# A change to a kernel

A Trainium2 kernel in Tile. Each change is traced through the code before it is run; then its result is given, and at the end why.

## The inputs

From the reference program:

~~~python
D_MODEL = 1024
BATCH = 1
SEQ = 512
DEPTH = 2
GRID_W = 64
CTX_LEN = 256
N_MIXERS = 2
N_ATTN_LAYERS = (DEPTH + N_MIXERS - 1) // N_MIXERS
N_RET_LAYERS = DEPTH // N_MIXERS
HEAD_DIM = 64
N_HEADS = D_MODEL // HEAD_DIM
N_KV_HEADS = N_HEADS // 4
GQA_GROUP = N_HEADS // N_KV_HEADS
WINDOW = 128
ATTN_BLOCK = 128
ATTN_PROJ = (N_HEADS + 2 * N_KV_HEADS) * HEAD_DIM
RET_HEADS = D_MODEL // 256
RET_QK_DIM = D_MODEL // RET_HEADS
RET_V_DIM = 2 * D_MODEL // RET_HEADS
RET_VWIDTH = 2 * D_MODEL
RET_CHUNK = 128
RET_PROJ = 2 * D_MODEL + 2 * RET_VWIDTH
D_FF = -(-8 * D_MODEL // (3 * 256)) * 256
ROPE_BASE = 10000.0
EPS = 1e-6
NEG_INF = -1e30
kernel_name = 'hybrid_swa_sink_retention_dit'
_drawn_inputs = setup_inputs
def setup_inputs(seed: int = 0) -> dict:
    key = jax.random.key(seed)
    ks = jax.random.split(key, 19)
    f32 = jnp.float32
    def nrm(k, shape, scale):
        return jax.random.normal(k, shape, f32) * scale
    gamma = 1.0 - 2.0 ** (-5.0 - np.arange(RET_HEADS))
    decay_init = jnp.asarray(np.log(gamma / (1.0 - gamma)), dtype=f32)
    return {
        'x': nrm(ks[0], (BATCH, SEQ, D_MODEL), 1.0),
        'c': nrm(ks[1], (BATCH, D_MODEL), 1.0),
        'ctx': nrm(ks[2], (BATCH, CTX_LEN, D_MODEL), 1.0),
        'c_ctx': nrm(ks[3], (D_MODEL,), 1.0),
        'ada_w': nrm(ks[4], (DEPTH, D_MODEL, 6 * D_MODEL), 0.5 * D_MODEL ** -0.5),
        'ada_b': nrm(ks[5], (DEPTH, 6 * D_MODEL), 0.02),
        'norm1_g': 1.0 + nrm(ks[6], (DEPTH, D_MODEL), 0.02),
        'norm2_g': 1.0 + nrm(ks[7], (DEPTH, D_MODEL), 0.02),
        'ffn_w_in': nrm(ks[8], (DEPTH, D_MODEL, 2 * D_FF), D_MODEL ** -0.5),
        'ffn_w_out': nrm(ks[9], (DEPTH, D_FF, D_MODEL), D_FF ** -0.5),
        'attn_w_qkv': nrm(ks[10], (N_ATTN_LAYERS, D_MODEL, ATTN_PROJ), D_MODEL ** -0.5),
        'attn_q_norm': 1.0 + nrm(ks[11], (N_ATTN_LAYERS, HEAD_DIM), 0.02),
        'attn_k_norm': 1.0 + nrm(ks[12], (N_ATTN_LAYERS, HEAD_DIM), 0.02),
        'attn_sink': nrm(ks[13], (N_ATTN_LAYERS, N_HEADS), 0.5),
        'attn_w_o': nrm(ks[14], (N_ATTN_LAYERS, N_HEADS * HEAD_DIM, D_MODEL), (N_HEADS * HEAD_DIM) ** -0.5),
        'ret_w_qkvg': nrm(ks[15], (N_RET_LAYERS, D_MODEL, RET_PROJ), D_MODEL ** -0.5),
        'ret_decay_logit': decay_init[None, None, :] + nrm(ks[16], (N_RET_LAYERS, 2, RET_HEADS), 0.01),
        'ret_gn_g': 1.0 + nrm(ks[17], (N_RET_LAYERS, RET_VWIDTH), 0.02),
        'ret_w_o': nrm(ks[18], (N_RET_LAYERS, RET_VWIDTH, D_MODEL), RET_VWIDTH ** -0.5),
    }
def setup_inputs(seed=0):
    import zlib
    import numpy as np
    out = dict(_drawn_inputs(seed))
    spreads = {}
    factors = {'norm1_g': 7.681,
     'norm2_g': 6.412,
     'attn_q_norm': 8.0,
     'attn_k_norm': 8.0,
     'attn_sink': 8.0,
     'ret_gn_g': 8.0}
    for name, (base, spread) in spreads.items():
        noise = np.random.default_rng([zlib.crc32(name.encode()), seed]).standard_normal(out[name].shape)
        drawn = base * np.exp(spread * noise) if base else spread * noise
        out[name] = jnp.asarray(drawn.astype(out[name].dtype))
    for name, factor in factors.items():
        out[name] = (out[name] * factor).astype(out[name].dtype)
    return out
~~~

## The kernel

This version passes the check below. Parts that the changes do not touch are left out, as marked.

~~~python
import math
from contextlib import ExitStack
import concourse.bass as bass
import concourse.tile as tile
from concourse import mybir
from concourse._compat import with_exitstack
F32 = mybir.dt.float32
F32R = mybir.dt.float32r
BF16 = mybir.dt.bfloat16
AF = mybir.ActivationFunctionType
ALU = mybir.AluOpType
P = 128
D = 1024
KT = D // P
SX = 512
SC = 256
HD = 64
NH = 16
NKV = 4
# ... lines 20 to 25 stand in the diff
WO_ADA = [(0, d) for d in range(8)]
SPLIT_AT = (2, 4)
HALVES = (slice(0, 256), slice(256, 512))
C_ADAB = 0
# ... lines 30 to 37 left out
N_SMALL = C_C + 16
NM = 7
# ... lines 40 to 46 stand in the diff
    NTOK = (SX, SC)
    grid = ctx.enter_context(tc.tile_pool(name="grid", bufs=1, side="right"))
    nc.vector.memset(grid.tile([P, 56], F32, name="off_grid"), 0.0)
    cp = ctx.enter_context(tc.tile_pool(name="cp", bufs=1, reuse_waits="tile"))
    rp = ctx.enter_context(tc.tile_pool(name="rp", bufs=1, reuse_waits="tile"))
    psJ = ctx.enter_context(tc.tile_pool(name="psJ", bufs=1, reuse_waits="tile", space=PSUM))
    def T(pool, cols, tag, bufs, dt=F32):
        return pool.tile([P, cols], dt, tag=tag, bufs=bufs, name=tag)
    def pj(n=512):
        return T(psJ, 512, "pj", 2)[:, :n]
# ... lines 57 to 60 left out
    ones = cp.tile([P, P], F32, name="ones_sb")
    nc.gpsimd.memset(ones, 1.0)
    eps = sm_t[:, C_EPS:C_EPS + 1]
# ... lines 64 to 69 stand in the diff
    nc.vector.tensor_scalar(qk_gain[:, 0:1], sm_t[:, C_QG:C_QG + 1], -0.25, None, op0=mult)
    nc.vector.tensor_scalar(qk_gain[:, 1:2], sm_t[:, C_KG:C_KG + 1], -2.0, None, op0=mult)
    nsink = cp.tile([P, NH], F32, name="nsink")
# ... lines 73 to 75 left out
    def after(ins, others):
        for o in others:
            tc.add_manual_dep(ins.ins, o.ins.name, order, reason="table set turn")
    def ln_exp_turn():
        pre = nc.scalar.preload_act_table_set("natural_log_exp_and_others")
        after(pre, turn["silu"])
        turn.update(pre=pre, lnexp=[], silu=[])
    def lnexp(*args, **kw):
        ins = nc.scalar.activation(*args, **kw)
# ... lines 85 to 88 left out
        ins = nc.scalar.activation(out_, in_, AF.Silu)
        after(ins, turn["silu"][:1] or turn["lnexp"])
        turn["silu"].append(ins)
    def fold_gain(l, s, which, d0=0, d1=8):
        g0 = (2 * l + which) * 8
        nc.vector.scalar_tensor_tensor(acol[l, s, which][:, d0:d1], mods[l, s][:, 3 * which + 1, d0:d1], 1.0,
                                       gm2[:, g0 + d0:g0 + d1], add, mult)
    wpos, wsel, ring = [0], [0], []
    def w_raw(pool=None, bufs=2):
        raw = T(pool or rp, 1024, "wraw", bufs)
        nc.sync.dma_start(raw, wst[wpos[0]])
        wpos[0] += 1
        return raw
    def w_parts(pool, own=2):
        bufs = own
        if ring:
            pool, bufs = ring[wsel[0] % len(ring)], 2
        elif wsel[0] % (2 + own) < 2:
            pool, bufs = rp, 2
        wsel[0] += 1
        return T(pool, 1024, "whi", bufs, F32R), T(pool, 1024, "wlo", bufs, F32R)
    def next_w(pool, own=2, raw=None, behind=(), late=()):
        raw = raw or w_raw()
        w = w_parts(pool, own)
        after(split(raw, *w, behind), late)
        return w
    def mm3(o, w, x, first, last):
        whi, wlo = w
        xhi, xlo = x
        nc.tensor.matmul(o, whi, xhi, start=first, stop=False)
        nc.tensor.matmul(o, wlo, xhi, start=False, stop=False)
        return nc.tensor.matmul(o, whi, xlo, start=False, stop=last)
# ... lines 121 to 123 left out
    def project_pair(ws, hs, os, between=None, at=2):
# ... lines 125 to 129 left out
    def split(t, hi, lo, behind=()):
        after(nc.scalar.copy(hi, t), behind)
        return nc.vector.tensor_tensor(lo, t, hi, op=sub)
    def load_stream(s, engines=(nc.sync, nc.sync)):
        res = []
# ... lines 135 to 148 left out
    def t_sq(n):
        return T(rp, 512, "sq", 2)[:, :n]
    def t_hn(n):
        return T(rp, 512, "hn", 2)[:, :n]
    def t_y(s):
        return T(rp, NTOK[s], f"y{s}", 1)
    def neg_half_rstd(y, z, tot, count, behind=()):
        after(lnexp(y, tot, AF.Ln, scale=1.0 / count, bias=eps), behind)
        lnexp(y, y, AF.Exp, scale=-0.5)
        ins = nc.scalar.activation(z, y, AF.Square, scale=0.5 / math.sqrt(count))
# ... lines 159 to 161 left out
    ssq = [None, None]
    def add_square(s, k, t, c=slice(None), eng=nc.vector, tmp=t_sq, fresh=True):
        if k == 0:
            if fresh:
                ssq[s] = t_y(s)
            return nc.scalar.activation(ssq[s][:, c], t[:, c], AF.Square)
        sq = tmp(NTOK[s])[:, c]
        ins = nc.scalar.activation(sq, t[:, c], AF.Square)
        eng.tensor_tensor(ssq[s][:, c], ssq[s][:, c], sq, op=add)
        return ins
    def rms(s, c=slice(None), bank=pj, behind=()):
        y = ssq[s][:, c]
        n = y.shape[1]
        tot = bank()[:, :n]
        after(nc.tensor.matmul(tot, ones, y, start=True, stop=True), behind)
        return neg_half_rstd(y, t_sq(n), tot, D)
    hpool = [None, None]
    def t_h(s):
        return T(hpool[s] or hpool[0], 512, ("h", "hc")[s], (16, 8)[s], F32R)
    def off_grid(pool, cols):
        nc.gpsimd.memset(T(pool, cols, "off%d" % cols, 1), 0.0)
    def h_tiles(s):
        hi = t_h(s)
# ... lines 185 to 187 left out
    def modulate(l, s, which, k, res, h, c=slice(None), t=None, behind=()):
# ... lines 189 to 192 left out
        hi, lo = h[0][:, c], h[1][:, c]
        b = mods[l, s][:, 3 * which, k:k + 1]
        nc.scalar.activation(hi, t, AF.Identity, bias=b)
# ... lines 196 to 202 left out
    def gated_add(s, l, part, d, o, res):
        return nc.vector.scalar_tensor_tensor(res[d], o, mods[l, s][:, part, d:d + 1], res[d], mult, add)
    def cond_rows(pool):
        cr = T(pool, 2048, "crow", 1)
        nc.sync.dma_start(cr, crow.broadcast_to([P, 2048]))
        for i in range(2):
            silu(cr[:, i * 1024:(i + 1) * 1024], cr[:, i * 1024:(i + 1) * 1024])
        return cr
    def ada_tile(l, part, d, streams, cr, behind, room):
        j = part * 8 + d
        w, res = T(room, 1024, "adaw", 1 if l else 3), []
# ... lines 214 to 221 left out
    A = ExitStack()
    psA = A.enter_context(tc.tile_pool(name="psA", bufs=1, reuse_waits="tile", space=PSUM))
    hpool[0] = A.enter_context(tc.tile_pool(name="hA", bufs=1, reuse_waits="tile", side="right"))
# ... lines 225 to 242 left out
    def ada_unit(u, w, bank=pT, ccol=ccol):
        part, d0 = u // 2, u % 2 * 4
# ... lines 245 to 249 left out
        rows = t_sq(P)
# ... lines 251 to 274 left out
        rows = t_sq(256)
# ... lines 276 to 281 left out
        bias = sm_t[:, C_ADAB:C_ADAB + 16].rearrange("p (f d) -> p f d", f=2)[:, :, 2 * q:2 * q + 2]
# ... lines 283 to 290 left out
    akv = AK.enter_context(tc.tile_pool(name="akv", bufs=1, reuse_waits="tile"))
    psS = ExitStack()
    ps_v = psS.enter_context(tc.tile_pool(name="psS", bufs=1, reuse_waits="tile", space=PSUM))
    St = ExitStack()
    st_p = St.enter_context(tc.tile_pool(name="st", bufs=1, reuse_waits="tile"))
    h = [[], []]
    raw = []
# ... lines 298 to 335 left out
    def squares0(s, ks=range(KT)):
# ... lines 337 to 342 left out
        rms(s, bank=pT)
    def hidden0(s, *ks, between=()):
        y, ts = ssq[s], []
# ... lines 346 to 359 left out
        ks = (2 * q, 2 * q + 1)
        turns = [(j, i, k) for k in ks for j in range(2) for i in range(2)] + [(j, 2, k) for j in range(2) for k in ks]
# ... lines 362 to 369 left out
        first = None
# ... lines 371 to 443 left out
        for i, (hi, lo) in enumerate(q0_rows):
# ... lines 445 to 460 left out
    ap = At.enter_context(tc.tile_pool(name="ap", bufs=1, reuse_waits="tile"))
    kx, kc = {}, {}
    off_grid(ap, 16)
    def key_parts(e, src, tag="k", bufs=8):
# ... lines 465 to 469 left out
        src = src[64 * e:64 * e + 64, :]
# ... lines 471 to 477 left out
    def make_q(j, rows=None):
# ... lines 479 to 567 left out
    psA2 = At.enter_context(tc.tile_pool(name="psA2", bufs=1, reuse_waits="tile", space=PSUM))
# ... lines 569 to 572 left out
    class Block:
# ... lines 574 to 636 left out
        def output(self):
# ... lines 638 to 640 left out
            for i, r in enumerate(self.factors if self.plain else ()):
                e, c = i % 2, slice(i // 2 * P, i // 2 * P + P)
                ins = nc.tensor.matmul(factor[64 * e:64 * e + 64, c], r.broadcast_to([P, 64]), ident, start=True, stop=True)
                tc.add_manual_dep(ins.ins, self.last.ins.name, run_dep, reason="value products in one run")
# ... lines 645 to 647 left out
            for ki, (t, tt) in enumerate(zip(self.keys, self.tt)):
                vg = vt[t][:, g * HD:(g + 1) * HD]
                f, l = ki == 0, ki == len(self.keys) - 1
                for e in range(2):
                    ins = nc.tensor.matmul(O[64 * e:64 * e + 64, :], vg, tt[:, 256 * e:256 * e + 256], start=f, stop=l)
                    if f:
                        tc.add_manual_dep(ins.ins, self.last.ins.name, run_dep, reason="value products in one run")
# ... lines 655 to 682 left out
    def splits_o(g, s, bp):
        def head(e):
            def go(behind):
                src = o_raw[g, s, bp][:, e * 256:e * 256 + 256]
                if o_t[s][2 * g + e] is None:
                    o_t[s][2 * g + e] = h_tiles(s)
                hi, lo = o_t[s][2 * g + e]
                cs = slice(bp * 256, bp * 256 + 256)
# ... lines 691 to 696 stand in the diff
    key_factor(2)
    for e in range(2):
# ... lines 699 to 701 left out
    t1 = cp.tile([P, 8], F32, name="lg_t1")
    t2 = cp.tile([P, 8], F32, name="lg_t2")
    t3 = cp.tile([P, 8], F32, name="lg_t3")
    after(nc.scalar.activation(t1, dec, AF.Abs), [turn["pre"], mask_end])
    lnexp(t1, t1, AF.Exp, scale=-1.0)
    nc.vector.tensor_scalar(t2, t1, 2.0, None, op0=add)
    nc.vector.reciprocal(t2, t2)
    nc.vector.tensor_tensor(t1, t1, t2, op=mult)
    nc.vector.tensor_tensor(t2, t1, t1, op=mult)
# ... lines 711 to 715 left out
    nc.vector.tensor_scalar(t1, dec, 0.0, None, op0=ALU.min)
# ... lines 717 to 727 left out
        ins = gated_add(1, 0, 2, d, o, cres)
# ... lines 729 to 732 left out
    late = [context[0], latent[0], context[1], latent[1], latent[2], latent[3]]
    parts_o = [p for sb in ((0, 0, 0), (0, 1, 0), (1, 1, 0), (2, 1, 0), (0, 0, 1), (1, 0, 0), (1, 0, 1),
                            (2, 0, 0), (2, 0, 1)) for p in splits_o(*sb)]
    PARTS_AT = {(2, 4): 2, (2, 5): 3, (3, 0): 3, (3, 1): 2, (3, 2): 2, (3, 3): 2, (3, 4): 2, (3, 5): 2}
    for g in range(NKV):
# ... lines 738 to 743 stand in the diff
                    piece()
            if (g, i) >= SPLIT_AT:
                first = len(parts_o) == 18
                for _ in range(PARTS_AT[g, i]):
                    parts_o.pop(0)([copy])
                if first:
                    wo0 = wpos[0]
                    cres = load_stream(1)
# ... lines 752 to 756 left out
    xr = load_stream(0)
    At.close()
    AK.close()
# ... lines 760 to 766 stand in the diff
    wsel[0] = 2
    ada_wo = [(part, d) for part in (3, 4) for d in range(4, KT)]
    for d4 in range(0, KT, 4):
        wpos[0] = wo0 + max(d4, 2)
        w = [next_w(wo_p) if d > 1 else wo_w[d] for d in range(d4, d4 + 4)]
        if d4 == 0:
            cr = cond_rows(wo_p)
# ... lines 774 to 788 left out
    def product(o, a, b, c0, first):
        for k in range(4):
            ws = slice(c0 + k * P, c0 + (k + 1) * P)
            (whi, wlo), (xhi, xlo) = (t[:, ws] for t in b), a(k)
            for i, (p, r) in enumerate(((whi, xhi), (wlo, xhi), (whi, xlo))):
                nc.tensor.matmul(o, p, r, start=first and k + i == 0, stop=k == 3 and i == 2,
                                 skip_group_check=not first)
    def quarter_sums(g, u, behind=(), later=()):
        l_, r_ = slice(0, 512), slice(512, 1024)
# ... lines 798 to 803 left out
    F = ExitStack()
    psF = F.enter_context(tc.tile_pool(name="psF", bufs=1, reuse_waits="tile", space=PSUM))
    Q = ExitStack()
    hq = Q.enter_context(tc.tile_pool(name="hq", bufs=1, reuse_waits="tile", side="right"))
    fp = F.enter_context(tc.tile_pool(name="fp", bufs=1, reuse_waits="tile"))
# ... lines 809 to 816 stand in the diff
        h1 = THIRDS[0]
        for k in range(KT):
            t, b, (hi, lo) = tm[k], mods[0, 0][:, 3, k:k + 1], A[k, 0]
            nc.vector.scalar_tensor_tensor(t[:, 0:SX], xr[k], acol[0, 0, 1][:, k:k + 1], ssq[0], mult, mult)
            ins = nc.scalar.activation(hi, t[:, h1], AF.Identity, bias=b)
            end = nc.vector.scalar_tensor_tensor(lo, t[:, h1], b, hi, add, sub)
# ... lines 823 to 825 left out
        rms(1, behind=behind)
# ... lines 827 to 837 left out
    park = T(fp, 2048, "crow", 1)
    def token_sums():
        h1, h2 = THIRDS
        for k in range(4):
# ... lines 842 to 851 stand in the diff
    def last_sum():
        for k in range(4):
            S[4, k] = parts(quarter())
            split(park[:, k * 384:(k + 1) * 384], *S[4, k])
# ... lines 856 to 873 stand in the diff
        return o
    def gate_half(w, i):
        t = t_hn(384)
# ... lines 877 to 889 stand in the diff
            t = t_sq(384)
            silu(t, X)
            finish_half(a, i, t, Y)
            if i == 0:
# ... lines 894 to 926 stand in the diff
        nc.vector.tensor_tensor(c11, c11, X, op=add)
# ... lines 928 to 989 stand in the diff
            more = T(fp, 2048, "crow", 1)
            w += [more[:, i * 512:(i + 1) * 512] for i in range(4)]
        for k in range(KT):
            nc.sync.dma_start(w[k], adaN[u, k // 2][:, k % 2 * 512:k % 2 * 512 + 512])
# ... lines 994 to 1044 stand in the diff
    qw = R.enter_context(tc.tile_pool(name="qw", bufs=1, reuse_waits="tile"))
    qa = R.enter_context(tc.tile_pool(name="qa", bufs=1, reuse_waits="tile"))
    qp = R.enter_context(tc.tile_pool(name="qp", bufs=1, reuse_waits="tile"))
    W4 = lambda n: T(psR, 512, n, 2)
# ... lines 1049 to 1058 stand in the diff
        nc.sync.dma_start(raw, wst[i])
        return raw
    def add_chunk(raw, i):
        nc.gpsimd.dma_start(raw, wst[i], accum_op=add)
    def split_chunk(raw, behind=()):
# ... lines 1064 to 1070 stand in the diff
        def of(n):
            if isinstance(n, int):
                return lambda k: [a[:, HALVES[n % 2 if n < 3 else n == 3]] for a in sums[2 * k + (n in (2, 3))]]
            return lambda k: first(4 * (n[1] == "2") + k, int(n[0]) - 1)
        return of
    def token_sums(hm, part, sh2, sums, behind=(), ops=(add, sub)):
        q1, q2 = HALVES
        shift = mods[1, 0][:, part]
        plus, minus = ops
        nc.vector.tensor_tensor(sh2[:, 0:4], shift[:, 0:4], shift[:, 4:8], op=plus)
        for k in range(4):
            t1, t2 = hm[k], hm[k + 4]
# ... lines 1083 to 1086 left out
            nc.vector.scalar_tensor_tensor(t2[:, q1], t2[:, q1], shift[:, k + 4:k + 5], t1[:, q1], add, minus)
            other_sums.append((t2, *sums[2 * k]))
        return mid
# ... lines 1090 to 1110 stand in the diff
        neg_half_rstd(ssq[1], t_sq(SC), ctx_sum[0], D, behind)
        h, last = norm_mod(1, 1, 0, cres)
        h_ctx.extend(h)
        return last
    def context_half(i):
        return lambda k: h_ctx[4 * i + k]
    def product_q(o, a, w, first):
        for k in range(4):
            xhi, xlo = a(k)
            for e in range(2):
                ws = slice(k * 256 + e * P, k * 256 + e * P + P)
# ... lines 1122 to 1125 left out
    def product_v(os, a, w, first, tiles=(0, 1), by_k=False):
# ... lines 1127 to 1134 left out
    def rope_pair(o, cos1, sin1, behind=()):
        res = []
# ... lines 1137 to 1145 left out
    def strips(hd, behind=()):
# ... lines 1147 to 1158 left out
        sums = []
# ... lines 1160 to 1173 left out
    def values_first(w, by_k=False):
        Y = [W4("Z"), W4("Z")]
        ins = product_v(Y, quarter_of("11"), w, True, by_k=by_k)
        vt = [T(rp, 512, "res", 12) for _ in range(4)]
        for t in range(2):
            nc.scalar.copy(vt[t], Y[t])
        return w, Y, vt, ins
    def context_values(w):
# ... lines 1182 to 1193 stand in the diff
        def other_values():
            b21 = [split_chunk(chunk(bv + i)) for i in (2, 3)]
            Xv = [W4("X"), W4("X")]
# ... lines 1197 to 1212 left out
        Y, X, kc = W4("Y"), W4("X"), W4("X")
# ... lines 1214 to 1238 left out
        w1 = split_chunk(r11)
        first = [] if hd else [last_split[0]]
        for ins in later:
# ... lines 1242 to 1288 left out
        gate = [T(qa, 512, "gate", 4) for _ in range(4)]
# ... lines 1290 to 1343 left out
        w1 = []
# ... lines 1345 to 1350 left out
        last = hd == RH - 1
# ... lines 1352 to 1365 left out
        lnexp(r, var, AF.Ln, bias=eps)
# ... lines 1367 to 1381 left out
        tps, turns = [], []
# ... lines 1383 to 1435 left out
        hM, hW, hX = (ctx.enter_context(tc.tile_pool(name=n, bufs=1, reuse_waits="tile", side="right"))
                      for n in ("hM", "hW", "hX"))
        ahead = []
        def first_weights(room, behind=()):
# ... lines 1440 to 1446 left out
        hm = [T(hM, 512, "hm", 8) for _ in range(KT)]
# ... lines 1448 to 1452 left out
        def second_norm(k, c, behind=()):
# ... lines 1454 to 1478 left out
        norm_end.append(rms(0, HALVES[0], behind=behind))
# ... lines 1480 to 1482 left out
    F = ExitStack()
    psF = F.enter_context(tc.tile_pool(name="psF", bufs=1, reuse_waits="tile", space=PSUM))
    fa = F.enter_context(tc.tile_pool(name="fa", bufs=1, reuse_waits="tile"))
    fp = F.enter_context(tc.tile_pool(name="fp", bufs=1, reuse_waits="tile"))
    ring += [rp, rp, hW, hW, fp, fp]
    wsel[0] = 4
# ... lines 1489 to 1492 left out
    def new_act():
        return T(fa, 512, "ax", 10, F32R), T(fa, 512, "ax", 10, F32R)
# ... lines 1495 to 1499 left out
        first_mult.append(nc.vector.tensor_tensor(t, t, uo, op=mult))
        first_end.append(split(t, *act))
        return act
    def first_two():
        banks = [(T(psF, 512, "X", 2), T(psF, 512, "Y", 2)) for _ in range(2)]
        for i in (1, 0):
            c = HALVES[i]
            for f, (go, uo) in enumerate(banks):
                project_pair(ahead[2 * f:2 * f + 2], half(i), (go[:, c], uo[:, c]), second_half if i > f else None, 5)
        return [finish(*b) for b in banks]
    def plain(w):
        go, uo = T(psF, 512, "X", 2), T(psF, 512, "Y", 2)
        for i, c in enumerate(HALVES):
            project(w[0], half(i), go[:, c])
            project(w[1], half(i), uo[:, c])
        return finish(go, uo)
    def seven(late=()):
# ... lines 1517 to 1525 left out
        X, Y, Z = (T(psF, 512, n, 2)[:, 0:SC] for n in "XYZ")
        t, up = t_hn(SX), t_sq(SX)
# ... lines 1528 to 1545 left out
        nc.vector.tensor_tensor(t, t, up, op=mult)
# ... lines 1547 to 1549 left out
    pending, copies, late = [], [], ()
    def act_parts(behind=()):
        ends = []
# ... lines 1553 to 1558 left out
    def output(acts, final):
        gsz = len(acts)
        nd = 1024 // (gsz * P)
        w, adds = [], []
        for d in range(KT):
            while len(w) * nd <= d:
                w.append(next_w(fp, 4, behind=ends if final and len(w) > 1 else copies[len(w):len(w) + 1]))
            wd = w[d // nd]
            o = pj()
            for k in range(gsz):
                c0 = k * nd * P + (d % nd) * P
                mm3(o, (wd[0][:, c0:c0 + P], wd[1][:, c0:c0 + P]), acts[k], k == 0, k == gsz - 1)
            ins = gated_add(0, 1, 5, d, o, xr)
            adds.append(ins)
            if len(first_adds) < 2:
                first_adds.append(ins)
                after(first_mult[2], [ins])
            if final:
                nc.sync.dma_start(out[:, d, :], xr[d])
        return adds[3:4]
    first = first_two()
    f, prev = 0, None
    for gsz in FFN_GROUPS:
        acts = []
# ... lines 1583 to 1594 left out
        prev = acts
    ends = act_parts()
# ... lines 1597 to 1600 left out
def _weight_stream(np, qkv, wo0, ffn_in, ffn_out, qkvg, wo1):
# ... lines 1602 to 1615 left out
    def ffn(w_in, w_out):
        def output(f0, gsz):
            nd = 1024 // (gsz * P)
            rows = w_out[f0 * P:(f0 + gsz) * P].reshape(gsz, P, D).transpose(1, 0, 2)
            for i in range(D // (nd * P)):
                ch.append(rows[:, :, i * nd * P:(i + 1) * nd * P].reshape(P, 1024))
        f0, prev = 0, None
        for gsz in FFN_GROUPS:
            for f in range(f0, f0 + gsz):
                ch.append(_cols(w_in, 128 * f, 128))
                ch.append(_cols(w_in, DFF + 128 * f, 128))
                if f == f0 and prev is not None:
                    output(*prev)
# ... lines 1629 to 1635 stand in the diff
        q = qkvg[:, 256 * hd:256 * hd + 256][:, perm].reshape(2, 4, P, 256).transpose(0, 2, 1, 3)
        ch += [k[0].reshape(P, 1024), k[1].reshape(P, 1024), q[0].reshape(P, 1024), q[1].reshape(P, 1024)]
# ... lines 1638 to 1640 left out
        rows = wo1[512 * hd:512 * hd + 512].reshape(4, P, D).transpose(1, 0, 2)
        for i in range(4):
# ... lines 1643 to 1648 stand in the diff
    pos = np.arange(SX)
    ar = ((pos // 64).astype(np.float32)[:, None] * inv).astype(np.float64)
# ... lines 1651 to 1653 left out
def _tables(np):
    f = np.float32
    consts = np.zeros((P, 256), f)
# ... lines 1657 to 1665 left out
    masks = np.concatenate([mz, mz, ml, mz, mr, mz, mz], 1).astype(f)
    cr, sr, cc, sc = _angles(np, 64)
    cos = np.concatenate([cr, cr, cc, cc], 1).T
    sin = np.concatenate([-sr, sr, -sc, sc], 1).T
    tabs0 = np.stack([np.concatenate([cos, cos]), np.concatenate([sin, sin])], 1)
    cr, sr, cc, sc = _angles(np, 256)
    tabs1 = np.stack([np.concatenate([cr, cc], 1).T, np.concatenate([sr, sc], 1).T], 1)
# ... lines 1673 to 1675 left out
    jtab = np.concatenate([j, np.maximum(dlt, 0), np.maximum(-dlt, 0),
                           (dlt >= 0).astype(f), (dlt <= 0).astype(f)], 1).astype(f)
    return consts, masks, np.ascontiguousarray(tabs0), np.ascontiguousarray(tabs1), jtab
def _layout(np, x, c, ctx, c_ctx, ada_w, ada_b, norm1_g, norm2_g, ffn_w_in, ffn_w_out, attn_w_qkv,
            attn_q_norm, attn_k_norm, attn_sink, attn_w_o, ret_w_qkvg, ret_decay_logit, ret_gn_g, ret_w_o):
    f = np.float32
    xT = np.ascontiguousarray(x[0].T.reshape(KT, P, SX).transpose(1, 0, 2))
    cT = np.ascontiguousarray(ctx[0].T.reshape(KT, P, SC).transpose(1, 0, 2))
    crow = np.concatenate([c[0], c_ctx])[None]
    small = np.zeros((P, N_SMALL), f)
# ... lines 1686 to 1696 left out
    consts, masks, tabs0, tabs1, jtab = _tables(np)
    adaN = np.ascontiguousarray(ada_w[0].reshape(4, 2, P, 12, 512).transpose(3, 0, 2, 1, 4).reshape(12, 4, P, D))
    adaQ = np.ascontiguousarray(ada_w[0, :, :2048].reshape(2, 4, P, 2, 4, 256).transpose(4, 3, 0, 2, 1, 5)
# ... lines 1700 to 1707 stand in the diff
    from concourse.bass_utils import run_bass_kernel_spmd
    nc = bacc.Bacc("TRN2", target_bir_lowering=False, num_devices=1)
    arrs = _layout(np, **{k: np.asarray(v) for k, v in inputs.items()})
    arrays, args = {}, []
    for name, a in arrs.items():
        arrays[f"in_{name}_dram"] = a
        args.append(nc.dram_tensor(f"in_{name}_dram", a.shape, mybir.dt.from_np(a.dtype),
                                   kind="ExternalInput").ap())
# ... lines 1716 to 1721 left out
~~~

## The check

Each version is built for the chip and then run in the instruction-level simulator with its race detector on. The run must end, and the outputs must be finite and agree with the reference within bounds. A version can fail by a data race, a semaphore race, a deadlock, NaN or inf, wrong values, a read of memory that it has not written, or a refusal by the build. The simulator fills memory that was never written with NaN and refuses most reads of bytes that still belong to an earlier tile. Tile gives a tile its slot at its first write; tiles of one tag take their slots in the order in which the code first writes them, while other ready work may be reordered; a deadlock over slots is found when the kernel is built. The race detector takes semaphore waits and drains, with what follows from them, as order. Queue order serves between TensorE's matmuls and transposes, except in the row-tile case below; on another engine it does not order a compute instruction's write after an earlier compute instruction's read, whatever the distance. It also counts as data races, when nothing orders them, two engines on one PSUM bank and 32-partition quadrant, reads included; two matmuls from different row tiles of one tiling mode into one bank and quadrant; and two Pool instructions in which different Q7 cores both read or both write the same 16 partitions, the cores being counted from each operand's start partition. A wait on an engine's compute instruction covers its earlier compute instructions. Most reads of SBUF or PSUM bytes last written under another tensor's name are refused, padding included.

## Change 1, to the kernel above

~~~diff
--- before.py
+++ after.py
@@ -20,6 +20,10 @@
 DFF = 2816
 FT = DFF // P
 FFN_GROUPS = (2, 4, 4, 4, 4, 4)
+PAIRS = FT // 2
+TURN = [p + PAIRS * j for p in range(PAIRS) for j in range(2)]
+GU_BATCH, GU_BATCHES = 5, 4
+FO_BATCHES = (6, 5)
 RH = 4
 EPS = 1e-6
 UNITS = (4, 5, 8, 6)
@@ -40,7 +44,7 @@
 PRB = 9
 TTB = 8
 @with_exitstack
-def dit_kernel(ctx, tc, xT, cT, crow, small, consts, masks, tabs0, tabs1, jtab, adaQ, adaN, adaT, wst, out):
+def dit_kernel(ctx, tc, xT, cT, crow, small, consts, masks, tabs0, tabs1, jtab, adaQ, adaN, adaT, wst, wgu, wfo, out):
     nc = tc.nc
     mult, add, sub = ALU.mult, ALU.add, ALU.subtract
     PSUM = bass.MemoryType.PSUM
@@ -64,6 +68,7 @@
     mods = {(l, s): cp.tile([P, 6, 8], F32, name=f"mod{l}{s}") for l in range(2) for s in range(2)}
     acol = {(l, s, w): cp.tile([P, 8], F32, name=f"acol{l}{s}{w}")
             for l, s, w in ((0, 0, 0), (0, 1, 0), (0, 0, 1), (0, 1, 1), (1, 0, 0), (1, 1, 0), (1, 0, 1))}
+    ngate = cp.tile([P, 2, 8], F32, name="ngate")
     gm2 = cp.tile([P, 32], F32, name="gm2")
     nc.vector.tensor_scalar(gm2, sm_t[:, C_G:C_G + 32], -2.0, None, op0=mult)
     qk_gain = cp.tile([P, 2], F32, name="qk_gain")
@@ -691,6 +696,35 @@
                 split(src, hi[:, cs], lo[:, cs], behind)
             return go
         return [head(0), head(1)]
+    dp = ctx.enter_context(tc.tile_pool(name="dp", bufs=1, space=bass.MemoryType.DRAM))
+    flat = lambda t: t.rearrange("a p n -> (a p n)").rearrange("(x y) -> x y", y=2048)
+    gu_sum = [dp.tile([2, GU_BATCH, P, 512], F32, name=f"gu_sum{b}") for b in range(GU_BATCHES)]
+    fo_sum = [dp.tile([4, n, P, 512], F32, name=f"fo_sum{b}") for b, n in enumerate(FO_BATCHES)]
+    def sum_copy(dst, src, behind):
+        after(nc.sync.dma_start(flat(dst), flat(src)), [behind])
+    def sum_add(dst, src, behind):
+        after(nc.gpsimd.dma_start(flat(dst), flat(src), accum_op=add), [behind])
+    def gu_steps(b):
+        rows = slice(2 + b * GU_BATCH, 2 + (b + 1) * GU_BATCH)
+        t = gu_sum[b]
+        return [lambda a: sum_copy(t[0], wgu[0, rows], a), lambda a: sum_copy(t[1], wgu[2, rows], a),
+                lambda a: sum_add(t[0], wgu[2, rows], a), lambda a: sum_add(t[1], wgu[3, rows], a)]
+    def fo_steps(b):
+        rows = slice(sum(FO_BATCHES[:b]), sum(FO_BATCHES[:b + 1]))
+        t = fo_sum[b]
+        return [lambda a: sum_copy(t[3], wfo[0, rows], a), lambda a: sum_copy(t[2], wfo[2, rows], a),
+                lambda a: sum_add(t[3], wfo[2, rows], a), lambda a: sum_add(t[2], wfo[3, rows], a),
+                lambda a: sum_copy(t[0], t[3], a), lambda a: sum_add(t[0], wfo[3, rows], a),
+                lambda a: sum_copy(t[1], t[0], a), lambda a: sum_add(t[1], wfo[1, rows], a)]
+    sum_turns = {}
+    def spread(steps, turns):
+        for st, n in zip(steps, turns):
+            sum_turns.setdefault(n, []).append(st)
+    spread(gu_steps(0), (1, 2, 4, 5))
+    spread(gu_steps(1), (5, 6, 8, 9))
+    spread(gu_steps(2), (9, 10, 12, 13))
+    spread(gu_steps(3), (13, 14, 16, 17))
+    spread(fo_steps(0), (3, 7, 11, 15, 17, 19, 21, 23))
     for piece in make_q(1):
         piece()
     rope_key(kn[2])
@@ -738,6 +772,8 @@
         final = g == NKV - 1
         for i, (s, b) in enumerate((latent + context, latent + context, mixed, late)[g]):
             copy = attend(g, s, b)
+            for st in sum_turns.get(6 * g + i, ()):
+                st(copy)
             first_copy = first_copy if i else copy
             if not final and i in (1, 3):
                 for piece in make_q(2 * g + 2 + i // 3):
@@ -760,7 +796,6 @@
     PLAIN = 2
     WIDE = SX + SC
     THIRDS = (slice(0, 384), slice(384, WIDE))
-    ACT = 1600
     E = ExitStack()
     ep = E.enter_context(tc.tile_pool(name="ep", bufs=1, reuse_waits="tile"))
     wo_p = A.enter_context(tc.tile_pool(name="wo", bufs=1, reuse_waits="tile"))
@@ -809,8 +844,8 @@
     quarter = lambda: T(hq, 768, "aq", 20, F32R)
     parts = lambda t: (t[:, 0:384], t[:, 384:768])
     bank = lambda n: T(psF, 512, n, 2)[:, 0:384]
-    fp32 = [T(ep, ACT, "act", 5) for _ in range(4)]
-    tm = [fp32[k % 4][:, k // 4 * WIDE:(k // 4 + 1) * WIDE] for k in range(KT)]
+    op_t = lambda: T(ep, WIDE, "op", 10)
+    tm = [op_t() for _ in range(KT)]
     A = {(k, 0): parts(T(ep, 768, "aq", 8, F32R)) for k in range(KT)}
     A.update({(k, 1): parts(quarter()) for k in range(KT)})
     def latent_shape():
@@ -842,10 +877,10 @@
             t1, t2 = tm[k], tm[k + 4]
             for j in (k, k + 4):
                 nc.scalar.activation(tm[j][:, h1], tm[j][:, h1], AF.Identity, bias=mods[0, 0][:, 3, j:j + 1])
-            nc.vector.tensor_tensor(t2[:, h2], t1[:, h2], t2[:, h2], op=add)
+            nc.vector.tensor_tensor(t2[:, h2], t1[:, h2], t2[:, h2], op=sub)
             nc.vector.tensor_tensor(t1[:, h2], t1[:, h1], t1[:, h2], op=sub)
             nc.vector.tensor_tensor(t1[:, h1], t2[:, h2], t1[:, h1], op=sub)
-            nc.vector.tensor_tensor(park[:, k * 384:(k + 1) * 384], t2[:, h1], t1[:, h1], op=sub)
+            nc.vector.tensor_tensor(park[:, k * 384:(k + 1) * 384], t2[:, h1], t1[:, h1], op=add)
             for n, t in ((1, t2[:, h2]), (3, t1[:, h2]), (2, t1[:, h1])):
                 S[n, k] = parts(quarter())
                 split(t, *S[n, k])
@@ -856,18 +891,27 @@
     S = {}
     operand = {"11": lambda k: A[k, 0], "12": lambda k: A[k + 4, 0], "22": lambda k: A[k + 4, 1],
                **{n: (lambda k, n=n: S[n, k]) for n in (1, 2, 3, 4)}}
-    def new_act():
-        a = T(ep, ACT, "act", 5, F32R)
-        c0 = 2 * SX + 48 * (made[0] > 0)
-        made[0] = (made[0] + 1) % made[1]
-        return (a[:, 0:SX], a[:, SX:2 * SX]), (a[:, c0:c0 + SC], a[:, c0 + SC:c0 + 2 * SC])
-    made = [0, 0]
+    pairs, saved = [], [dp.tile([7, 2, P, 384], F32, name=f"saved{m}") for m in range(PAIRS // 2 + 1)]
+    def new_act(j):
+        if j == 0:
+            pairs.append((op_t(), op_t()))
+        return [t[:, j * 384:(j + 1) * 384] for t in pairs[-1]]
     def finish_half(a, i, t, up):
-        nc.vector.tensor_tensor(t, t, up, op=mult)
-        if i == 0:
-            return split(t, *(p[:, 0:384] for p in a[0]))
-        split(t[:, 0:P], *(p[:, 384:SX] for p in a[0]))
-        return split(t[:, P:384], *a[1])
+        return nc.vector.tensor_tensor(a[i], t, up, op=mult)
+    def pair_sums():
+        k = len(pairs) - 1
+        a, b = pairs[-1]
+        h1, h2 = THIRDS
+        c, d = op_t(), op_t()
+        nc.vector.tensor_tensor(b[:, h1], b[:, h1], b[:, h2], op=sub)
+        nc.vector.tensor_tensor(c[:, h1], b[:, h1], a[:, h1], op=sub)
+        nc.vector.scalar_tensor_tensor(d[:, h1], c[:, h1], -1.0, b[:, h2], mult, sub)
+        end = nc.vector.tensor_tensor(c[:, h2], a[:, h2], c[:, h1], op=add)
+        for i, t in enumerate((a, b, c)):
+            nc.gpsimd.dma_start(saved[k // 2][2 * i:2 * i + 2, k % 2].rearrange("a p n -> p a n"),
+                                t.rearrange("p (a n) -> p a n", a=2))
+        nc.gpsimd.dma_start(saved[k // 2][6, k % 2], d[:, h1])
+        return end
     def project_half(w, i, tag):
         o = bank(tag)
         project(w, [A[k, i] for k in range(KT)], o)
@@ -877,13 +921,13 @@
         silu(t, project_half(w, i, "X"))
         return t
     def plain(w, ts=()):
-        a = new_act()
+        a = new_act(1)
         ts = [*ts, *(gate_half(w[0], i) for i in range(len(ts), 2))]
         for i in range(2):
             finish_half(a, i, ts[i], project_half(w[1], i, "Y"))
-        return a
+        pair_sums()
     def first_two(w, w1):
-        a, ts = new_act(), []
+        a, ts = new_act(0), []
         for i in range(2):
             X, Y = bank("X"), bank("Y")
             project_pair(w, [A[k, i] for k in range(KT)], (X, Y), None if i else context_shape)
@@ -894,33 +938,43 @@
                 for shift in context_shifts:
                     after(shift, turn["silu"][-1:])
                 ts.append(gate_half(w1[0], 0))
-        return a, plain(w1, ts)
+        plain(w1, ts)
     def raw_turn():
         raws[0] += 1
-        return w_raw(None if raws[0] % 3 else fp, 2 if raws[0] % 3 else 1)
+        return T(rp if raws[0] % 3 else fp, 1024, "wraw", 2 if raws[0] % 3 else 1)
+    two = lambda t, n=2: t[:, 0:512 * n].rearrange("p (a n) -> p a n", a=n)
+    rows_of = lambda src: src.rearrange("a p n -> p a n")
+    def whole(i, pos):
+        raw = T(rp, 1024, "wraw", 2)
+        nc.sync.dma_start(two(raw), rows_of(wgu[2 * i:2 * i + 2, pos]))
+        return raw
     def ada_next(behind):
         if ada_q:
             ada_tile(*ada_q.pop(0), cr, [behind], fp)
-    def seven():
+    def seven(pos):
         g, u = raw_turn(), raw_turn()
+        t1 = op_t()[:, 0:512]
+        sums = gu_sum[(pos - 2) // GU_BATCH][:, (pos - 2) % GU_BATCH]
+        nc.sync.dma_start(two(g), rows_of(wgu[0:2, pos]))
+        nc.sync.dma_start(t1, sums[0])
+        nc.sync.dma_start(u[:, 512:1024], wgu[3, pos])
+        nc.sync.dma_start(u[:, 0:512], sums[1])
         l_, r_ = slice(0, 512), slice(512, 1024)
         b11 = w_parts(fp, 1)
         split(g, *b11)
-        t1 = T(fp, 512, "bhi", 1, F32R), T(fp, 512, "blo", 1, F32R)
-        nc.vector.tensor_tensor(g[:, l_], u[:, l_], g[:, l_], op=sub)
-        split(g[:, l_], *t1)
-        nc.vector.tensor_tensor(g[:, l_], u[:, r_], g[:, l_], op=sub)
-        nc.vector.tensor_tensor(g[:, r_], g[:, r_], g[:, l_], op=sub)
+        w1 = T(fp, 512, "bhi", 1, F32R), T(fp, 512, "blo", 1, F32R)
+        split(t1, *w1)
+        nc.vector.tensor_tensor(g[:, l_], t1, u[:, r_], op=add)
+        nc.vector.tensor_tensor(g[:, r_], g[:, r_], g[:, l_], op=add)
         b24 = w_parts(fp, 1)
         half = split(g, *b24)
-        nc.vector.tensor_tensor(u[:, l_], u[:, r_], u[:, l_], op=sub)
         b3 = w_parts(fp, 1)
         split(u, *b3)
         if cr:
             ada_next(half)
         X, Y, Z = bank("X"), bank("Y"), bank("Z")
         c11, c12, c22, c21 = t_hn(384), t_hn(384), t_sq(384), t_sq(384)
-        a = new_act()
+        a = new_act(pos % 2)
         product(Y, operand["11"], b11, 0, True)
         nc.scalar.copy(c11, Y)
         product(X, operand["12"], b11, 512, True)
@@ -928,62 +982,81 @@
         silu(c11, c11)
         product(Y, operand[2], b24, 0, False)
         nc.scalar.copy(c12, Y)
-        product(Z, operand[1], t1, 0, True)
+        product(Z, operand[1], w1, 0, True)
         nc.scalar.copy(c21, Z)
         product(Y, operand[3], b3, 0, False)
         nc.scalar.copy(c22, Y)
-        nc.vector.tensor_tensor(c22, c22, c21, op=add)
+        nc.vector.tensor_tensor(c22, c21, c22, op=sub)
         product(Z, operand[4], b3, 512, False)
-        nc.vector.tensor_tensor(c12, c12, Z, op=add)
+        nc.vector.tensor_tensor(c12, Z, c12, op=sub)
         finish_half(a, 0, c11, c12)
         product(Y, operand["22"], b24, 512, False)
         silu(c21, Y)
-        return a, finish_half(a, 1, c21, c22)
+        end = finish_half(a, 1, c21, c22)
+        return pair_sums() if pos % 2 else end
     streams = ((0, xr), (1, cres))
-    ctx_sum = []
-    def square_and_stats(s, d, t):
-        if s == 0:
-            add_square(s, d, t)
-            return
-        if d == 1:
-            ln_exp_turn()
-            rms(0)
-            ctx_sum.append(pj(SC))
-        for k in ((d - 2,) if 1 < d < KT - 1 else range(KT - 3, KT) if d == KT - 1 else ()):
-            sq = t_sq(SC)
-            nc.scalar.activation(sq, cres[k], AF.Square)
-            nc.tensor.matmul(ctx_sum[0], ones, sq, start=k == 0, stop=k == KT - 1, skip_group_check=True)
-    def spare_w(late=()):
-        raw, w = w_raw(), (T(fp, 1024, "wraw", 1, F32R), T(fp, 1024, "adaw", 1, F32R))
+    def spare_w(raw, late=()):
+        w = T(fp, 1024, "wraw", 1, F32R), T(fp, 1024, "adaw", 1, F32R)
         after(split(raw, *w), late)
         return w
-    def output(acts, final):
-        gsz = len(acts)
-        nd = 1024 // (gsz * P)
-        w = []
-        def one(s, res, d):
-            while len(w) * nd <= d:
-                w.append(spare_w() if final and len(w) == 2 else next_w(fp, 1, raw_turn()))
-            wd = w[d // nd]
-            o = bank("X" if final else "Z")[:, 0:SC] if s else pj()
-            for k in range(gsz):
-                c0 = k * nd * P + (d % nd) * P
-                mm3(o, (wd[0][:, c0:c0 + P], wd[1][:, c0:c0 + P]),
-                    acts[k][s], k == 0, k == gsz - 1)
-            ins = gated_add(s, 0, 5, d, o, res)
-            if cr and not final and s == 0 and d % 2:
-                ada_next(ins)
-            if final:
-                square_and_stats(s, d, res[d])
-        if final:
-            for st in streams:
-                for d in range(KT):
-                    one(*st, d)
+    T0, T1 = THIRDS
+    def fo_weights(kind, m, n):
+        raw = raw_turn()
+        if kind < 4:
+            src = wfo[kind, 2 * m:2 * m + n]
         else:
-            for d0 in range(0, KT, 2):
-                for st in streams:
-                    for d in (d0, d0 + 1):
-                        one(*st, d)
+            b = int(2 * m >= FO_BATCHES[0])
+            k0 = 2 * m - b * FO_BATCHES[0]
+            src = fo_sum[b][kind - 4, k0:k0 + n]
+        nc.sync.dma_start(two(raw, n), rows_of(src))
+        w = w_parts(fp, 1)
+        split(raw[:, 0:512 * n], *(t[:, 0:512 * n] for t in w))
+        return w
+    def fo_tokens(i, m, n):
+        raw = op_t()
+        nc.sync.dma_start(raw[:, 0:384 * n].rearrange("p (a n) -> p a n", a=n), rows_of(saved[m][i, 0:n]))
+        x = T(ep, WIDE, "aq", 8, F32R), T(ep, WIDE, "aq", 8, F32R)
+        split(raw[:, 0:384 * n], *(t[:, 0:384 * n] for t in x))
+        return x
+    def fo_product(o, i, kind, first, per_step=()):
+        for m in range((PAIRS + 1) // 2):
+            n = min(2, PAIRS - 2 * m)
+            x, w = fo_tokens(i, m, n), fo_weights(kind, m, n)
+            for j in range(n):
+                xs = [t[:, j * 384:(j + 1) * 384] for t in x]
+                for d in range(4):
+                    ws = slice(j * 512 + d * P, j * 512 + (d + 1) * P)
+                    for e, (p, r) in enumerate(((w[0], xs[0]), (w[1], xs[0]), (w[0], xs[1]))):
+                        ins = nc.tensor.matmul(o[d], p[:, ws], r, start=first and 2 * m + j + e == 0,
+                                               stop=2 * m + j == PAIRS - 1 and e == 2, skip_group_check=True)
+            for go in per_step[m:m + 1]:
+                go(ins)
+    def fo_add(o, d0, half, minus=False):
+        ends = []
+        for d in range(d0, d0 + 4):
+            for s, c, n in (((0, T0, 0),) if half == 0 else ((1, slice(0, SC), P), (0, slice(384, SX), 0))):
+                t = streams[s][1][d][:, c]
+                g = ngate[:, s, d:d + 1] if minus else mods[0, s][:, 5, d:d + 1]
+                src = o[d - d0][:, n:n + t.shape[1]]
+                ends.append(nc.vector.scalar_tensor_tensor(t, src, g, t, mult, add))
+        return ends
+    squares = [0, 0]
+    def add_squares(c, ds):
+        for d in ds:
+            new = squares[c == T0] == 0
+            squares[c == T0] = 1
+            cols = T0 if c == T0 else slice(384, SX)
+            if new:
+                nc.scalar.activation(ssq[0][:, cols], xr[d][:, cols], AF.Square)
+            else:
+                sq = t_sq(SX)[:, cols]
+                nc.scalar.activation(sq, xr[d][:, cols], AF.Square)
+                nc.vector.tensor_tensor(ssq[0][:, cols], ssq[0][:, cols], sq, op=add)
+    def context_squares(ds, first, last):
+        for d in ds:
+            sq = t_sq(SC)
+            nc.scalar.activation(sq, cres[d], AF.Square)
+            nc.tensor.matmul(ctx_sum[0], ones, sq, start=d == first, stop=d == last, skip_group_check=True)
     def unit(u):
         w = [T(hq, 768, "aq", 20)[:, 0:512] for _ in range(KT - 4 * (u == 11))]
         if u == 11:
@@ -994,51 +1067,88 @@
         return ada_unit(u, w, pj, columns)
     ada_both = [(1, part, d, (0, 1)) for part in (0, 1) for d in range(KT)]
     ada_one = [(1, part, d, (0,)) for part in (2, 3, 4, 5) for d in range(KT)]
-    ada_q = [t for i, both in enumerate(ada_both) for t in (both, *ada_one[2 * i:2 * i + 2])]
+    ada_q = [t for pair in zip(ada_both, ada_one) for t in pair] + ada_one[16:]
     wsel[0] = 0
     raws = [0]
-    made[:] = 0, FFN_GROUPS[0]
     cr = None
     last_shape, shape_end = latent_shape()
-    first = first_two([next_w(fp, 1), next_w(fp, 1)], [next_w(fp, 1, late=[shape_end]), spare_w([shape_end])])
+    first_two([next_w(fp, 1, whole(0, 0)), next_w(fp, 1, whole(1, 0))],
+              [next_w(fp, 1, whole(0, 1), late=[shape_end]), spare_w(whole(1, 1), [shape_end])])
     columns = cond_columns(hq)
     cond_silu(columns)
     ends = [unit(10), unit(11)]
     token_sums()
-    f, prev = 0, None
-    for gsz in FFN_GROUPS:
-        acts = []
-        made[:] = 0, gsz
-        for i in range(gsz):
-            if f < PLAIN:
-                acts.append(first[f])
-                if f == 1:
-                    ends.pop(0)()
-            else:
-                if f == PLAIN:
-                    last_sum()
-                a, end = seven()
-                acts.append(a)
-                if f == PLAIN:
-                    ends.pop(0)()
-                if f == 4:
-                    cr = cond_rows(fp)
-                if f > 3 and (i or f == 6):
-                    ada_next(end)
-            if i == 0 and prev is not None:
-                output(prev, False)
-            f += 1
-        prev = acts
-    assert not ada_q
+    ends.pop(0)()
+    for pos in range(2, FT):
+        if pos == 2:
+            last_sum()
+        end = seven(pos)
+        if pos == 2:
+            ends.pop(0)()
+            for s in range(2):
+                nc.vector.tensor_scalar(ngate[:, s], mods[0, s][:, 5], -1.0, None, op0=mult)
+        if pos == 4:
+            cr = cond_rows(fp)
+        if pos > 3 and pos % 6 != 5:
+            ada_next(end)
     Q.close()
     H = ExitStack()
     hpool[0] = H.enter_context(tc.tile_pool(name="hR", bufs=1, reuse_waits="tile", side="right"))
-    wsel[0] = 0
-    output(prev, True)
+    fo_y = [bank("Y"), bank("Y"), bank("Z"), bank("Z")]
+    fo_z = lambda: [bank("X"), bank("X"), pj(384), pj(384)]
+    ada_steps = [ada_next] * 3
+    fo_product(fo_y, 0, 0, True, ada_steps)
+    fo_add(fo_y, 0, 0)
+    z = fo_z()
+    fo_product(z, 1, 1, True, ada_steps)
+    fo_add(z, 0, 0)
+    fo_product(fo_y, 4, 4, False, ada_steps)
+    fo_add(fo_y, 4, 0, True)
+    z = fo_z()
+    fo_product(z, 2, 7, True, ada_steps + ada_steps[:1])
+    fo_add(z, 4, 1)
+    fo_product(fo_y, 6, 6, False, ada_steps)
+    assert not ada_q
+    fo_add(fo_y, 4, 1, True)
+    fo_add(fo_y, 0, 1)
+    fo_product(z, 5, 3, False)
+    fo_add(z, 4, 0)
+    h_rest = [(T(hpool[0], 512, "aq", 11, F32R), T(hpool[0], 512, "aq", 11, F32R)) for _ in range(4)]
+    h_first = [T(hpool[0], 512, "aq", 11, F32R) for _ in range(3)]
+    off_grid(hpool[0], 16)
+    h_first.insert(0, T(hpool[0], 512, "aq0", 1, F32R))
+    hm = [T(hpool[0], 512, "qk", 8) for _ in range(KT)]
+    def first_quarters(k, half):
+        if k < 4:
+            return h_first[k][:, 0:SC], h_first[k][:, SC:2 * SC]
+        return [a[:, HALVES[half]] for a in h_rest[k - 4]]
+    def latent_norm(half, ks, behind=()):
+        b, y, c = mods[1, 0], ssq[0], HALVES[half]
+        for k in ks:
+            t = hm[k][:, c]
+            after(nc.vector.scalar_tensor_tensor(t, xr[k][:, c], acol[1, 0, 0][:, k:k + 1], y[:, c], mult, mult), behind)
+            if k > 3 or half == 0:
+                hi, lo = first_quarters(k, half)
+                nc.scalar.activation(hi, t, AF.Identity, bias=b[:, 0, k:k + 1])
+                nc.vector.scalar_tensor_tensor(lo, t, b[:, 0, k:k + 1], hi, add, sub)
+    y = [bank("Y"), bank("Y"), bank("Z"), bank("Z")]
+    fo_product(y, 3, 5, True)
+    for l, s, w in ((1, 0, 0), (1, 1, 0), (1, 0, 1)):
+        fold_gain(l, s, w)
+    ln_exp_turn()
+    ssq[0] = t_y(0)
+    add_squares(T0, range(KT))
+    rms(0, HALVES[0])
+    latent_norm(0, range(KT))
+    add_squares(T1, range(4, KT))
+    ctx_sum = [pj(SC)]
+    context_squares(range(4, KT), 4, 3)
+    fo_add(y, 0, 1)
+    context_squares(range(4), 4, 3)
+    add_squares(T1, range(4))
+    rms(0, HALVES[1])
     F.close()
     E.close()
-    for l, s, w in ((1, 0, 0), (1, 1, 0), (1, 0, 1)):
-        fold_gain(l, s, w)
     R = ExitStack()
     hS = H.enter_context(tc.tile_pool(name="hS", bufs=1, reuse_waits="tile", side="right"))
     psR = R.enter_context(tc.tile_pool(name="psR", bufs=1, reuse_waits="tile", space=PSUM))
@@ -1049,10 +1159,6 @@
     hpool[1] = qp
     off_grid(qp, 48)
     h_sum = [(T(hS, 512, "sA", 16, F32R), T(hS, 512, "sA", 16, F32R)) for _ in range(KT)]
-    h_rest = [(T(hpool[0], 512, "aq", 11, F32R), T(hpool[0], 512, "aq", 11, F32R)) for _ in range(4)]
-    h_first = [T(hpool[0], 512, "aq", 11, F32R) for _ in range(3)]
-    off_grid(hpool[0], 16)
-    h_first.insert(0, T(hpool[0], 512, "aq0", 1, F32R))
     chunk_base = wpos[0]
     def chunk(i, own=False):
         raw = T(qw, 1024, "wx", 4) if own else T(rp, 1024, "wraw", 2)
@@ -1064,7 +1170,7 @@
         w = w_parts(hpool[0])
         last_split[0] = split(raw, *w, behind)
         return w
-    last_split, rope_end, rope_sum, hm, other_sums = [None], [None], [None], [], []
+    last_split, rope_end, rope_sum, other_sums = [None], [None], [None], []
     def t_qk(dt=F32R):
         return T(hpool[0], 512, "qk", 8, dt)
     def operands(first, sums):
@@ -1090,21 +1196,7 @@
     def other_parts():
         while other_sums:
             split(*other_sums.pop(0))
-    def first_quarters(k, half):
-        if k < 4:
-            return h_first[k][:, 0:SC], h_first[k][:, SC:2 * SC]
-        return [a[:, HALVES[half]] for a in h_rest[k - 4]]
     quarter_of = operands(first_quarters, h_sum)
-    def latent_norm(ks, behind=()):
-        b, y = mods[1, 0], ssq[0]
-        for k in ks:
-            hm.append(t_qk(F32))
-            t = hm[k]
-            after(nc.vector.scalar_tensor_tensor(t, xr[k], acol[1, 0, 0][:, k:k + 1], y, mult, mult), behind)
-            c = HALVES[0] if k < 4 else slice(0, SX)
-            hi, lo = first_quarters(k, 0) if k < 4 else h_rest[k - 4]
-            nc.scalar.activation(hi, t[:, c], AF.Identity, bias=b[:, 0, k:k + 1])
-            nc.vector.scalar_tensor_tensor(lo, t[:, c], b[:, 0, k:k + 1], hi, add, sub)
     h_ctx = []
     def context_norm(behind):
         ssq[1] = t_y(1)
@@ -1182,12 +1274,11 @@
         c = [pj(), pj()]
         product_v(c, context_half(0), w, True)
         return c
-    latent_norm(range(2))
     wsel[0] = 2
     b11 = first_weights_v(0)
-    latent_norm(range(2, KT), [last_split[0]])
     b11, Yv, vt, ins = values_first(b11, True)
-    normed = context_norm([ins])
+    normed = context_norm([])
+    latent_norm(1, range(KT))
     for hd in range(RH):
         bq = chunk_base + 16 * hd
         bv, bg = bq + 4, bq + 8
@@ -1629,7 +1720,6 @@
             prev = (f0, gsz)
             f0 += gsz
         output(*prev)
-    ffn(ffn_in[0], ffn_out[0])
     perm = np.concatenate([np.arange(0, 64), np.arange(128, 192), np.arange(64, 128), np.arange(192, 256)])
     for hd in range(RH):
         k = qkvg[:, 1024 + 256 * hd:1280 + 256 * hd][:, perm].reshape(2, 4, P, 256).transpose(0, 2, 1, 3)
@@ -1643,6 +1733,12 @@
             ch.append(rows[:, :, 256 * i:256 * i + 256].reshape(P, 1024))
     ffn(ffn_in[1], ffn_out[1])
     return np.ascontiguousarray(np.stack(ch))
+def _quarters(np, w_in, w_out):
+    gate, up = (w_in[:, i * DFF:(i + 1) * DFF].reshape(2, 4, P, FT, P).transpose(0, 3, 2, 1, 4).reshape(2, FT, P, 512)
+                for i in range(2))
+    wgu = np.ascontiguousarray(np.concatenate([gate, up])[:, TURN])
+    wfo = w_out.reshape(2, PAIRS, P, 2, 512).transpose(3, 0, 1, 2, 4).reshape(4, PAIRS, P, 512)
+    return wgu, np.ascontiguousarray(wfo)
 def _angles(np, head_dim):
     ax = head_dim // 2
     inv = (np.float32(10000.0) ** (-np.arange(0, ax, 2, dtype=np.float32) / np.float32(ax))).astype(np.float32)
@@ -1700,8 +1796,9 @@
                                 .reshape(4, 2, 2, P, D))
     adaT = np.ascontiguousarray(ada_w.transpose(0, 2, 1).reshape(2, 48, P, D))
     wst = _weight_stream(np, attn_w_qkv[0], attn_w_o[0], ffn_w_in, ffn_w_out, ret_w_qkvg[0], ret_w_o[0])
+    wgu, wfo = _quarters(np, ffn_w_in[0], ffn_w_out[0])
     return dict(xT=xT, cT=cT, crow=crow, small=small, consts=consts, masks=masks, tabs0=tabs0, tabs1=tabs1,
-                jtab=jtab, adaQ=adaQ, adaN=adaN, adaT=adaT, wst=wst)
+                jtab=jtab, adaQ=adaQ, adaN=adaN, adaT=adaT, wst=wst, wgu=wgu, wfo=wfo)
 def kernel(**inputs):
     import numpy as np
     import concourse.bacc as bacc
~~~

### Trace

1. The diff, hunk by hunk.
   - Constants: `PAIRS` = 11, `TURN`, `GU_BATCHES` = 4, `FO_BATCHES = (6, 5)`. New inputs `wgu`, `wfo`. New `ngate` in `cp`.
   - Before the attention loop: DRAM pool `dp`, tiles `gu_sum0..3`, `fo_sum0..1`, the step lists and `sum_turns`. Inside the loop, steps run by `6 * g + i`.
   - `ep`: tag `act` (5 x 1600) becomes `op` (10 x 768). `tm` moves to it.
   - `token_sums`, `pair_sums`, `seven`: signs change, activations go to DRAM `saved`.
   - `output` is replaced by `fo_weights`, `fo_tokens`, `fo_product`, `fo_add` over banks X, Y, Z and pj.
   - Part of the layer 1 norm moves ahead of `F.close()`. The weight stream drops FFN 0. `_quarters` is added.

2. Host layouts. `wgu` is gate K-half 0, gate K-half 1, up K-half 0, up K-half 1: call these B11, B21, B12, B22. Each row is `[P, 4*128]` in k order, so `two(raw)` gives k 0..7 across 1024 columns, as `project` expects. `TURN[pos]` is feature tile pos//2 + 11*(pos%2). `wfo` index is 2*column half + feature half, giving B11, B21, B12, B22 with 11 pairs. The stream: `wpos[0]` ends at wo0 + 8, and with `ffn(ffn_in[0], ...)` gone the qkvg chunks begin exactly there. This closes.

3. Gate/up signs. `token_sums` makes S1 = A21-A22, S3 = A11-A21, S2 = S1-A11 and park = A12+S2. `seven` makes t1 = B11+B12, `g` = [t1+B22 | B21+t1+B22], `u` = [B12+B22 | B22]. This is Winograd on A·D and D·B·D with D = diag(1,-1).
   - Y after S2 is U2. Z is -P5, and then -P5-P3, since park is the negated S4.
   - `c12 = Z - c12` gives the up product for half 0. `c22 = c21 - c22` gives -(U3+P5), the up product for half 1. Y with A22 times (B21+T2) gives the half 1 gate.
   The algebra is right.

4. Output signs. `pair_sums` saves indices 0..6 as A11, A12, S1, A22, S2, A12+S2 and S3; `d` is -c-A22 = A11-A21. `fo_steps` intends t[3] = B11+B12, t[2] = B12+B22, t[0] = t[3]+B22, t[1] = t[0]+B21.
   - C11 takes (0,0) and (1,1). C12 takes -U2 plus z after (5,3). C22 takes z after (2,7) minus U3. C21 takes U3 plus (3,5).
   - `fo_add` for half 1 takes context from column 128 and latent 384..511 from column 0, matching the 768-wide order.
   The formulae close, provided the sums exist for all eleven pairs.

5. Who writes each sum? `gu_steps` is spread for b = 0, 1, 2, 3, rows 2..6, 7..11, 12..16, 17..21, four steps each on turns 1..17. The loop visits 24 turns, 0 to 23, so all 16 steps run. `seven` at pos 2 reads batch 0 entry 0, at pos 11 batch 1 entry 4, at pos 21 batch 3 entry 4. All are written.
   For `fo_sum` the only call is `spread(fo_steps(0), (3, 7, 11, 15, 17, 19, 21, 23))`. It writes `fo_sum[0]`, six rows, in eight steps. `fo_steps(1)` has no call among the added lines, and the untouched lines cannot name a function that is new.

6. Is `fo_sum[1]` read? `fo_product` runs m = 0..5. In the first kind-4 product, `fo_product(fo_y, 4, 4, False, ada_steps)`:
   - m = 0: 2m = 0, b = 0, rows 0..1 of `fo_sum[0][0]`; written.
   - m = 2: rows 4..5, b = 0; written.
   - m = 3: `b = int(2 * m >= FO_BATCHES[0])` is int(6 >= 6) = 1, k0 = 0, so `src = fo_sum[1][0, 0:2]`.
   - m = 5: n = 1, k0 = 4, again batch 1.
   `nc.sync.dma_start(two(raw, n), rows_of(src))` therefore loads DRAM bytes that no instruction has written. Kinds 5, 6 and 7 do the same. The raw tile is split and multiplied into Y and Z, then added to `xr[4..7]`. This holds on every schedule. A DRAM tile with no first write may not even have a slot; either way the fault is a read of unwritten memory.

7. Could something stop it earlier? The slots of `op`: eight `tm`, two for pair 0, then `c` and `d` need slots of `tm` tiles, freed by `token_sums`, which comes later in the code. `token_sums` reads nothing from `c` or `d`, and its `aq` slots come from the ada units, whose visible lines use neither `c` nor `d`, so other ready work can free them. No cycle shows.

8. DRAM accumulation: `flat` makes rows of 2048 fp32, 160 or 192 of them. The Trainium skill (the DMA page) allows accumulation only from GpSimd and gives 2048 as the CCE element maximum; `sum_add` uses `nc.gpsimd` and meets that figure. It also warns that accumulates beside another access of the same bytes need the earlier semaphore; these are DRAM tiles of Tile, which orders same-tile copies and adds.

9. PSUM: X2, Y2, Z2 and pj2 make eight banks. `fo_y` holds Y, Z; `z` holds X, pj. `z` is read after P5 and accumulated later with `first` false, and the PSUM page allows a synchronised read in the middle of a group. `rms` and `ctx_sum` take pj only after `z` is done. This closes.

10. Ada count: 48 entries in `ada_q`. Inside `seven`, pos 5..21 gives 17; in the loop, 18 minus pos 5, 11 and 17 gives 15; `ada_steps` gives 3+3+3+4+3 = 16. The total is 48, so `assert not ada_q` holds. `ngate` is written at pos 2 after both units of part 5 have ended.

11. Norm order: `add_squares(T0, ...)` fills ssq columns 0..383 before `rms(0, HALVES[0])`, and T1 fills 384..511 before the second `rms`. `latent_norm(1, ...)` comes after that. `fold_gain` precedes the first use of `acol[1, 0, 0]`. This closes.

12. Space and tags: `op` takes 30720 bytes a partition against 32000 for `act`; `ngate` adds 192 bytes. `raw_turn` asks 1 slot of `wraw` in `fp`, and `spare_w` asks 1. The total cannot be formed from the printed lines.

13. Weighing. The certain fault is step 6: pairs 6..10 of the four output weight sums are loaded from `fo_sum[1]`, which has no writer. The forecast is a refused or NaN-filled read of memory never written, first at the m = 3 load of kind 4, classed by its cause rather than by the NaN it would spread.

Verdict before the run: it reads memory that it has not written, or goes out of bounds (chance of passing: 3 in 100).

### Result

The version produced NaN or inf.

~~~text
NonfiniteError: fo_sum1_1180 has 131072 nan elements, 100%
~~~

## Trying a fix

Steps 5 and 6 found this fault: `fo_sum1` has no writer. The 131072 NaN elements are one two-row load, 2 x 128 x 512, fitting kind 4 at m = 3. A repair must run all eight `fo_steps(1)` steps, in order, inside the attention loop.

~~~diff
--- before.py
+++ after.py
@@ -726,4 +726,5 @@
     spread(gu_steps(3), (13, 14, 16, 17))
     spread(fo_steps(0), (3, 7, 11, 15, 17, 19, 21, 23))
+    spread(fo_steps(1), (4, 8, 12, 16, 18, 20, 22, 23))
     for piece in make_q(1):
         piece()
~~~

The eight turns lie within 0 to 23 and rise, so each copy precedes the add or copy that needs it. The steps fill all four sums for rows 6 to 10. Each flattened batch has 160 rows of 2048, the shape already used for gate and up. No SBUF space is added. What remains is a fault later in the output products or the moved norm, which the failed run may not have reached; the printed algebra and PSUM counts close. Chance of passing: 88 in 100.

The patched version passed the check.

The pass confirms that the unfilled batch was the only fault the check met; the patched version was not run on a chip. The patch cures it by filling all four sums, and gives up nothing of the change. "must run all eight `fo_steps(1)` steps, in order, inside the attention loop" is too strong: calls in the `for pos in range(2, FT)` loop, before `fo_product`, would also serve.

## Why change 1 failed

The rule comes from the check and the code: every byte that goes into a product must be written before it is read, and the simulator fills never-written memory with NaN. Before the change, `output` took its weights through `next_w` and `spare_w` from `wst`, an input filled by the host, so no sum in DRAM had to be made first.

A chip would be harmed too, by the code: whatever HBM held in those bytes would become weights for pairs 6 to 10 and enter `xr` and `cres` (not run).

The trace in hindsight. Steps 5 and 6 decided the case and hold. The result is reported as NaN, the fill of that never-written memory, where the verdict named the unwritten read.

Step 12 is false in "`ngate` adds 192 bytes": `[P, 2, 8]` in fp32 is 64 bytes a partition. Its space total rested on lines not printed; that doubt is settled, since the build passed and the patched version keeps those lines. Step 6's doubt about an unwritten DRAM tile is settled as well: the read took place.

Step 7 leaned on ada-unit lines that are left out; the build found no cycle. The runs showed no second fault.

To carry over. When precomputed sums are split into batches, list for each batch the call that fills it and the first index that reads it, and check that the loop consuming scheduled steps reaches their turn numbers.
